# A change to a kernel

A Trainium2 kernel in Tile for eight cores. Each change is traced through the code before it is run; then its result is given, and at the end why.

## The inputs

From the reference program:

~~~python
D_MODEL = 1024
BATCH = 1
SEQ = 256
DEPTH = 2
PLE_DIM = 256
D_FF = 2752
M_HEADS = 4
M_HEAD_DIM = 256
M_WIDTH = M_HEADS * M_HEAD_DIM
M_CHUNK = 64
CONV_K = 4
A_Q_HEADS = 16
A_KV_HEADS = 4
A_HEAD_DIM = 64
A_GROUP = A_Q_HEADS // A_KV_HEADS
A_WIDTH = A_Q_HEADS * A_HEAD_DIM
A_KV_WIDTH = A_KV_HEADS * A_HEAD_DIM
WINDOW = 128
A_BLOCK = 128
EPS = 1e-6
N_IN = 4 * M_WIDTH + 2 * M_HEADS + A_WIDTH + 2 * A_KV_WIDTH + 2 * D_MODEL
kernel_name = "hybrid_mlstm_swa_macaron_ple"
_drawn_inputs = setup_float32
def setup_float32(seed: int = 0) -> dict:
    key = jax.random.key(0)
    ks = jax.random.split(key, 32)
    def w(k, fan_in, fan_out, scale=1.0):
        return jax.random.normal(k, (DEPTH, fan_in, fan_out), jnp.float32) * (scale * fan_in ** -0.5)
    def gain(k, n):
        return 1.0 + 0.05 * jax.random.normal(k, (DEPTH, n), jnp.float32)
    f_bias = jnp.linspace(3.0, 6.0, M_HEADS, dtype=jnp.float32)[None, :] + 0.1 * jax.random.normal(ks[10], (DEPTH, M_HEADS), jnp.float32)
    return {
        "x": jax.random.normal(ks[0], (BATCH, SEQ, D_MODEL), jnp.float32),
        "p": jax.random.normal(ks[1], (DEPTH, BATCH, SEQ, PLE_DIM), jnp.float32),
        "ffn1_norm": gain(ks[2], D_MODEL),
        "ffn1_w_gate": w(ks[3], D_MODEL, D_FF),
        "ffn1_w_up": w(ks[4], D_MODEL, D_FF),
        "ffn1_w_down": w(ks[5], D_FF, D_MODEL, 0.5),
        "mix_norm": gain(ks[6], D_MODEL),
        "w_in": w(ks[7], D_MODEL, N_IN),
        "m_conv_w": jax.random.normal(ks[8], (DEPTH, CONV_K, 2 * M_WIDTH), jnp.float32) * (CONV_K ** -0.5),
        "m_conv_b": 0.02 * jax.random.normal(ks[9], (DEPTH, 2 * M_WIDTH), jnp.float32),
        "m_igate_b": 0.1 * jax.random.normal(ks[11], (DEPTH, M_HEADS), jnp.float32),
        "m_fgate_b": f_bias,
        "m_out_norm": gain(ks[12], M_WIDTH),
        "a_q_norm": gain(ks[13], A_HEAD_DIM),
        "a_k_norm": gain(ks[14], A_HEAD_DIM),
        "a_sinks": 0.5 * jax.random.normal(ks[15], (DEPTH, A_Q_HEADS), jnp.float32),
        "w_branch_m": w(ks[16], M_WIDTH, D_MODEL),
        "w_branch_a": w(ks[17], A_WIDTH, D_MODEL),
        "w_out": w(ks[18], D_MODEL, D_MODEL, 0.5),
        "ffn2_norm": gain(ks[19], D_MODEL),
        "ffn2_w_gate": w(ks[20], D_MODEL, D_FF),
        "ffn2_w_up": w(ks[21], D_MODEL, D_FF),
        "ffn2_w_down": w(ks[22], D_FF, D_MODEL, 0.5),
        "ple_norm": gain(ks[23], D_MODEL),
        "ple_gate_w": w(ks[24], D_MODEL, D_MODEL),
        "ple_proj_w": w(ks[25], PLE_DIM, D_MODEL, 0.5),
    }
def setup_float32(seed=0):
    import zlib
    import numpy as np
    out = dict(_drawn_inputs(seed))
    spreads = {}
    factors = {'ffn1_norm': 3.786,
     'mix_norm': 3.174,
     'm_conv_b': 46.192,
     'm_igate_b': 200.0,
     'm_out_norm': 5.676,
     'a_q_norm': 8.0,
     'a_k_norm': 8.0,
     'a_sinks': 56.852,
     'ffn2_norm': 4.157,
     'ple_norm': 37.663}
    for name, (base, spread) in spreads.items():
        noise = np.random.default_rng([zlib.crc32(name.encode()), seed]).standard_normal(out[name].shape)
        drawn = base * np.exp(spread * noise) if base else spread * noise
        out[name] = __import__('jax').numpy.asarray(drawn.astype(out[name].dtype))
    for name, factor in factors.items():
        out[name] = (out[name] * factor).astype(out[name].dtype)
    return out
def setup_inputs():
    return {k: jnp.asarray(v).astype(jnp.bfloat16) for k, v in setup_float32(0).items()}
~~~

## The kernel

This version passes the check below. Parts that the changes do not touch are left out, as marked.

~~~python
import math
import concourse.bass as bass
from concourse import mybir
BF = mybir.dt.bfloat16
HF = mybir.dt.float16
F32 = mybir.dt.float32
AF = mybir.ActivationFunctionType
ALU = mybir.AluOpType
AX = mybir.AxisListType
GROUP = [list(range(8))]
ALL = ("core_a", "core_b", "hbm")
PAIR = ("core_a", "core_b")
P = 128
T = 256
KC = 8
EPS = 1e-6
HALF = (slice(0, 128), slice(128, 256))
def input_shard_spec():
    return {
        "ffn1_w_gate": (None, None, ALL),
        "ffn1_w_up": (None, None, ALL),
        "ffn1_w_down": (None, ALL, None),
# ... lines 23 to 38 left out
def kernel(tc, ins, outs):
    nc = tc.nc
    pid = nc.sync.partition_id()
    head = nc.sync.snap(pid // 2)
    with (
        tc.sbuf_pool(name="const", bufs=1) as cp,
        tc.sbuf_pool(name="wts", bufs=1) as wp,
        tc.sbuf_pool(name="exch", bufs=1) as xp,
        tc.sbuf_pool(name="work", bufs=2) as kp,
        tc.psum_pool(name="ps", bufs=1) as pp,
    ):
        Kernel(tc, nc, ins, outs, pid, head, cp, wp, xp, kp, pp).run()
class Kernel:
    def __init__(self, tc, nc, ins, outs, pid, head, cp, wp, xp, kp, pp):
        self.tc, self.nc, self.ins, self.outs = tc, nc, ins, outs
        self.pid, self.head = pid, head
        self.cp, self.wp, self.xp, self.kp, self.pp = cp, wp, xp, kp, pp
    def const(self, name, shape, dt):
        return self.cp.tile(shape, dt, name=name, tag=name)
    def work(self, name, shape, dt, bufs=2):
        if name in ("it", "ft", "ab", "lf", "nm"):
            return self.kp.tile(shape, dt, name=name, tag="rowf", bufs=3)
        if name in ("am", "d2", "hm", "ma", "mm", "tp", "pls", "gz"):
            return self.kp.tile(shape, dt, name=name, tag="f32", bufs=4)
        if name in ("hb", "ho"):
            return self.kp.tile(shape, dt, name=name, tag={"hb": "hg", "ho": "sq"}[name], bufs=2)
        if name in ("aqk", "ar", "tg", "asq", "qn", "act", "hmb", "ha", "mg", "e2"):
            bufs = 1
        return self.kp.tile(shape, dt, name=name, tag=name, bufs=bufs)
    def psA(self, name, dt=F32, shape=None):
        return self.pp.tile(shape or [P, 512], dt, name=name, tag="A", bufs=4)
    def psB(self, name, dt=F32, shape=None):
        return self.pp.tile(shape or [P, 512], dt, name=name, tag="B", bufs=3)
    def psS(self, name, dt=F32, shape=None):
        return self.pp.tile(shape or [P, 512], dt, name=name, tag="S", bufs=1)
# ... lines 74 to 103 left out
    def table(self, name):
        self.nc.scalar.preload_act_table_set({"silu": "silu_and_others", "ln": "natural_log_exp_and_others"}[name])
    def mm(self, *a, **k):
        self.last = self.nc.tensor.matmul(*a, **k)
        return self.last
    def warm(self, n):
        if n <= 0:
            return
        pw = self.psS("wm")
        for _ in range(n):
            self.nc.tensor.matmul(pw[:], self.wz[:, 0:P], self.wz[:], start=True, stop=True)
    def emit(self, gate):
        key, cost, fn = self.queue.pop(0)
        d = fn()
        if gate is not None:
            self.tc.add_manual_dep(d.ins, gate.ins.name, mybir.DependencyInfo(mybir.DependencyClass.Sync, mybir.DependencyReason.DATA), reason="weight load pacing")
        return cost
    def pump(self, us, gate=None):
        self.credit = min(self.credit + us, 6.0)
        while self.queue and self.credit > 0.5 * self.queue[0][1]:
            self.credit -= self.emit(gate or self.last)
    def need(self, nm, L):
        while any(q[0] == (nm, L) for q in self.queue):
            self.emit(self.last)
        return self.W[{"mix": "mix", "pps": "ple", "f1d": "f1", "f2d": "f2"}.get(nm[:3], nm), L]
    def plan(self):
        nc, ins = self.nc, self.ins
        pid, head = self.pid, self.head
        self.W, self.queue, self.credit = {}, [], 0.0
        W = self.W
        def lazy(key, name, shape, bufs=2):
            def get():
                d = W.setdefault(key, {})
                if name not in d:
                    d[name] = self.wtile(name, shape, bufs)
                return d[name]
            return get
        def add(key, cost, out, src):
            self.queue.append((key, cost, lambda: nc.sync.dma_start(out=out(), in_=src())))
        def ffn(L, nm, key):
            step = 4 if (key, L) == ("f1", 0) else 2
            key = (key, L)
            wg, wu, wd = lazy(key, "wg", [P, KC, 344]), lazy(key, "wu", [P, KC, 344]), lazy(key, "wd", [P, 3, 1024])
            for t, n in ((wg, "_w_gate"), (wu, "_w_up")):
                for k in range(0, KC, step):
                    add(key, 0.26 * step, lambda t=t, k=k: t()[:, k : k + step, :], lambda n=n, k=k: ins[nm + n][L].rearrange("(k p) f -> p k f", p=P)[:, k : k + step, :])
            d = ins[nm + "_w_down"]
# ... lines 151 to 156 left out
        def mix(L):
            key = ("mix", L)
            win = ins["w_in"]
            def sub(n):
                return ("mix" + n, L)
            def sl(s, t, c0, off, n, cost, ks=(0, 8)):
                add(sub(s), cost, lambda: t()[:, ks[0] : ks[1], c0 : c0 + n], lambda: win[L, :, bass.ds(off, n)].rearrange("(k p) f -> p k f", p=P)[:, ks[0] : ks[1], :])
            qk = lazy(key, "wqk", [P, KC, 256])
            for o in range(2):
                sl("qk", qk, o * P, pid * P + o * 1024, P, 1.4)
            aqk = lazy(key, "waqk", [P, KC, 256])
            sl("aqk", aqk, 0, pid * P + 4104, P, 1.4)
            t = lazy(key, "wifr", [P, KC, 8])
            add(sub("if"), 0.45, lambda: t()[:], lambda: win[L, :, 4096:4104].rearrange("(k p) f -> p k f", p=P))
            g = lazy(key, "wgt", [P, KC, 384])
            sl("aqj", aqk, 128, head * 64 + 5128, 64, 0.8)
            v = lazy(key, "wv", [P, KC, 320])
            for k in (0, 4):
                sl("v", v, 0, pid * P + 2048, P, 0.73, (k, k + 4))
# ... lines 176 to 178 left out
            for k in (0, 4):
                sl("o", g, 0, pid * P + 3072, P, 0.73, (k, k + 4))
            b = lazy(key, "wb", [P, 3, KC, P])
            half = ((0, 4), (4, 8))
            def br(o, n):
                for k, e in half:
                    add(sub("b"), 0.73, lambda k=k, e=e: b()[:, o, k:e], lambda k=k, e=e: ins[n][L].rearrange("(k p) f -> p k f", p=P)[:, k:e, :])
# ... lines 186 to 192 left out
        def ple(L):
            key = ("ple", L)
            wg, wp, pn = lazy(key, "wpg", [P, KC, P]), lazy(key, "wpp", [P, 2, P]), lazy(key, "pn", [P, 2, T])
            kp = ("pps", L)
            add(kp, 0.4, lambda: pn()[:], lambda: ins["p"][L, 0].rearrange("(a p) f -> p a f", p=P))
            add(kp, 0.4, lambda: wp()[:], lambda: ins["ple_proj_w"][L].rearrange("(k p) f -> p k f", p=P))
            def rest():
                for k in (0, 4):
                    add(key, 0.73, lambda k=k: wg()[:, k : k + 4], lambda k=k: ins["ple_gate_w"][L].rearrange("(k p) f -> p k f", p=P)[:, k : k + 4])
            return rest
        for L in range(2):
# ... lines 204 to 208 left out
    def share(self, L, name, shape, dt, init=None, bufs=1):
        key = (L, name)
        if key not in self.shared:
            t = self.work(name, shape, dt, bufs=bufs)
            if init is not None:
                init(t)
            self.shared[key] = t
        return self.shared[key]
# ... lines 217 to 259 left out
    def masks(self):
        nc = self.nc
        self.maskT = self.const("maskT", [P, P], BF)
        nc.gpsimd.memset(self.maskT[:], 0.0)
        nc.gpsimd.affine_select(self.maskT[:], self.maskT[:], pattern=[[1, P]], compare_op=ALU.is_ge, fill=-1e30, base=0, channel_multiplier=-1)
        self.maskA = self.const("maskA", [P, 2, P], BF)
        nc.gpsimd.memset(self.maskA[:], 0.0)
        nc.gpsimd.affine_select(self.maskA[:, 0, :], self.maskA[:, 0, :], pattern=[[1, P]], compare_op=ALU.is_gt, fill=-1e30, base=0, channel_multiplier=-1)
        nc.gpsimd.affine_select(self.maskA[:, 1, :], self.maskA[:, 1, :], pattern=[[-1, P]], compare_op=ALU.is_ge, fill=-1e30, base=0, channel_multiplier=1)
    def exchange_tiles(self):
        xp = self.xp
        n = 3
        self.hT = [xp.tile([P, KC, T], HF, name=f"hT{i}", tag=f"hT{i}") for i in range(n)]
        self.st = [xp.tile([8, T], BF, name=f"st{i}", tag=f"st{i}") for i in range(n)]
        self.a2a = [xp.tile([P, KC, T], HF, name=f"a2a{i}", tag=f"a2a{i}") for i in range(2)]
        self.hmG = xp.tile([P, KC, T], HF, name="hmG", tag="hmG")
        self.haG = xp.tile([P, KC, T], HF, name="haG", tag="haG")
        self.mgG = xp.tile([P, KC, T], HF, name="mgG", tag="mgG")
        self.qkG = xp.tile([P, 8, 2, T], HF, name="qkG", tag="qkG")
        self.outG = xp.tile([P, 2, KC, P], BF, name="outG", tag="outG")
        return [t[:] for t in [*self.hT, *self.st, *self.a2a, self.hmG, self.haG, self.mgG, self.qkG, self.outG]]
    def sem(self):
        s = self.cc.sems[self.sem_i]
        self.sem_i += 1
        return s
    def gather(self, dst, src, pat="R p f -> S p R f", **kw):
        s = self.sem()
        kw = kw or {"repeat": pat}
        inc = self.cc.remote_dma_broadcast_einops(dst, src, remote_sem=s, **kw)
        self.cc.wait_inc(s, inc, acquire=[dst])
    def load_x(self):
        nc = self.nc
        x = self.ins["x"]
        self.xa = self.kp.tile([P, 2, 1024], BF, name="xa", tag="dn", bufs=1)
        for a in range(2):
            nc.sync.dma_start(out=self.xa[:, a, :], in_=x[0, a * P : (a + 1) * P, :])
        self.xo = self.const("xo", [P, 2, P], BF)
        self.prow = self.const("prow", [10, P], BF)
        self.frow = self.const("frow", [8, P], BF)
        ins = self.ins
        nc.scalar.dma_start(out=self.frow[:], in_=ins["ffn1_norm"][0].rearrange("(k p) -> k p", p=P))
        self.crow = self.const("crow", [10, 2 * P], BF)
    def pool_params(self):
        nc, ins = self.nc, self.ins
        for i, n in enumerate(("mix_norm", "ffn2_norm", "ple_norm", "m_out_norm")):
            nc.gpsimd.dma_start(out=self.prow[2 + 2 * i : 4 + 2 * i, :], in_=ins[n][:, :])
        self.arow = self.const("arow", [4, P], BF)
        for i, n in enumerate(("a_q_norm", "a_k_norm")):
            nc.gpsimd.dma_start(out=self.arow[2 * i : 2 * i + 2, 0:64], in_=ins[n][:, :])
        self.sinkb = self.const("sink_b", [P, 4], BF)
        nc.gpsimd.dma_start(out=self.sinkb[:], in_=ins["a_sinks"][:, :].flatten()[None, :].to_broadcast([P, 4]))
        self.gbb = self.const("gb_b", [1, 4], BF)
        nc.gpsimd.dma_start(out=self.gbb[:, 0:2], in_=ins["m_igate_b"][:, :].rearrange("l o -> o l"))
        nc.gpsimd.dma_start(out=self.gbb[:, 2:4], in_=ins["m_fgate_b"][:, :].rearrange("l o -> o l"))
    def early_params(self):
        nc, ins = self.nc, self.ins
        nc.sync.dma_start(out=self.prow[0:2, :], in_=ins["ffn1_norm"][:, bass.ds(self.pid * P, P)])
        nc.sync.dma_start(out=self.xo[:], in_=ins["x"][0, :, bass.ds(self.pid * P, P)].rearrange("(a p) f -> p a f", p=P))
    def late_params(self):
        nc, ins = self.nc, self.ins
        for o in range(2):
            nc.sync.dma_start(out=self.crow[0:8, o * P : (o + 1) * P], in_=ins["m_conv_w"][:, :, bass.ds(self.pid * P + o * 1024, P)].rearrange("l j c -> (l j) c"))
            nc.sync.dma_start(out=self.crow[8:10, o * P : (o + 1) * P], in_=ins["m_conv_b"][:, bass.ds(self.pid * P + o * 1024, P)])
    def first_input(self):
        nc = self.nc
        xT = self.xT = self.hT[2]
        self.warm(7)
        self.gf = self.const("gf", [P, 8], F32)
        pw = self.psS("pgf", BF, [P, 8])
        nc.tensor.transpose(pw[:], self.frow[:], self.ident[0:8, 0:8])
        nc.vector.tensor_copy(self.gf[:], pw[:])
        self.xms = self.const("xms", [P, 2], F32)
        self.table("silu")
        junk = self.kp.tile([P, 1024], BF, name="junk", tag="sc", bufs=2)
        for a in range(2):
            nc.scalar.activation(junk[:], self.xa[:, a, :], AF.Square, scale=1.0 / 32, accum_out=self.xms[:, a : a + 1])
        for half in range(2):
            pt = self.psA("xtp", BF, [P, 4, T])
            for a in range(2):
                for k in range(4):
                    kk = half * 4 + k
                    nc.tensor.transpose(pt[:, k, a * P : (a + 1) * P], self.xa[:, a, kk * P : (kk + 1) * P], self.ident[:])
            for k in range(4):
                kk = half * 4 + k
                if kk in (4, 6):
                    nc.scalar.activation(xT[:, kk, :], pt[:, k, :], AF.Copy, scale=self.gf[:, kk : kk + 1])
                else:
                    nc.vector.tensor_scalar(xT[:, kk, :], pt[:, k, :], self.gf[:, kk : kk + 1], None, ALU.mult)
    def params_a(self):
        nc = self.nc
        pw = self.psB("pgp", BF, [P, 16])
        nc.tensor.transpose(pw[:, 0:10], self.prow[:], self.ident[0:10, 0:10])
        pt = self.psB("pt", BF, [P, T])
        for a in range(2):
            nc.tensor.transpose(pt[:, a * P : (a + 1) * P], self.xo[:, a, :], self.ident[:])
        self.gp = self.const("gp", [P, 10], F32)
        nc.vector.tensor_copy(self.gp[:], pw[:, 0:10])
        nc.vector.tensor_copy(self.h[:], pt[:])
        self.gph = self.const("gph", [P, 8], F32)
        nc.vector.tensor_scalar(self.gph[:], self.gp[:, 0:8], 0.5, None, ALU.mult)
    def params_b(self):
        nc = self.nc
        pc = self.psA("pcw", BF, [P, 2, 16])
        for i in range(2):
            nc.tensor.transpose(pc[:, i, 0:10], self.crow[:, i * P : (i + 1) * P], self.ident[0:10, 0:10])
        self.cwp = self.const("cwp", [P, 2, 10], F32)
        nc.vector.tensor_copy(self.cwp[:], pc[:, :, 0:10])
    def params_c(self):
        nc = self.nc
        pw = self.psS("pga", BF, [P, 16])
        nc.tensor.transpose(pw[:, 10:14], self.arow[:], self.ident[0:4, 0:4])
        self.ga = self.const("ga", [P, 4], F32)
        nc.vector.tensor_copy(self.ga[:], pw[:, 10:14])
        self.gaa = self.const("gaa", [64, 2], F32)
        nc.vector.tensor_tensor(self.gaa[:], self.ga[0:64, 0:2], self.ga[0:64, 2:4], ALU.mult)
    def pool_consts(self):
        nc = self.nc
        self.ghead = nc.gpsimd.snap(nc.gpsimd.partition_id() // 2)
        nc.gpsimd.tensor_copy(self.arow[:, 64:128], self.arow[:, 0:64])
        self.sink = self.const("sink", [P, 4], F32)
        nc.gpsimd.tensor_copy(self.sink[:], self.sinkb[:])
        self.nsink = self.const("nsink", [P, 4], F32)
        nc.gpsimd.tensor_scalar(self.nsink[:], self.sink[:], -1.0, None, ALU.mult)
        self.gb = self.const("gb", [1, 4], F32)
        nc.gpsimd.tensor_copy(self.gb[:], self.gbb[:])
    def conv_diag(self, L):
        nc = self.nc
        dg = self.wp.tile([P, 2, 4, P], BF, name="dg", tag="dg", bufs=1)
        for i in range(2):
            for j in range(4):
                nc.vector.tensor_scalar(dg[:, i, j, :], self.ident[:], self.cwp[:, i, 4 * L + j : 4 * L + j + 1], None, ALU.mult)
        return dg
    def wtile(self, name, shape, bufs):
        return self.wp.tile(shape, BF, name=name, tag=name, bufs=bufs)
    def pre_h(self, gi):
        if gi is None:
            return None
        hgp = self.work("hgp", [P, T], F32, bufs=1)
        self.nc.vector.tensor_scalar(hgp[:], self.h[:], self.gp[:, gi : gi + 1], None, ALU.mult)
        return hgp
    def send_h(self, x, src, hgp, gi):
        nc = self.nc
        ts = HALF[x]
        i = self.hi % 3
        hg = self.work("hg", [P, P], HF)
        self.hg = nc.vector.scalar_tensor_tensor(hg[:], src, self.gph[:, gi : gi + 1], hgp[:, ts], ALU.mult, ALU.add)
        self.gather(self.hT[i][:, :, ts], hg[:])
        nc.vector.scalar_tensor_tensor(self.h[:, ts], src, 0.5, self.h[:, ts], ALU.mult, ALU.add)
        sq = self.work("sq", [P, P], BF)
        self.sqi = nc.scalar.activation(sq[:], self.h[:, ts], AF.Square)
        self.hi += x
        return sq, i
    def send_st(self, x, sq):
        nc = self.nc
        ts = HALF[x]
        sq, i = sq
        ps = self.psS("pst", F32, [1, P])
        nc.tensor.matmul(ps[:], self.ones[:, 0:1], sq[:], start=True, stop=True)
        row = self.work("row", [1, P], BF)
        nc.scalar.activation(row[:], ps[:], AF.Copy)
        self.gather(self.st[i][:, ts], row[:], pat="R p f -> S (R p) f")
    def defer(self, x, sq):
        self.pend.append((x, sq))
    def flush(self):
        for x, sq in self.pend:
            self.send_st(x, sq)
        self.pend = []
    def recv(self):
        i = (self.hi - 1) % 3
        return self.hT[i], self.st[i]
    def rstd_col(self, x, st, k=1.0):
        nc = self.nc
        rcol = self.work("rcol", [P, 1], F32, bufs=4)
        vc = self.work("vc", [P, 1], F32)
        if st is None:
            nc.vector.tensor_scalar(vc[:], self.xms[:, x : x + 1], EPS, None, ALU.add)
        else:
            ps = self.psA("pcol", F32, [P, 1])
            self.mm(ps[:], st[:, HALF[x]], self.inv_d[:], start=True, stop=True)
            nc.vector.tensor_scalar(vc[:], ps[:], k, k * EPS, ALU.mult, ALU.add)
        nc.gpsimd.tensor_tensor(rcol[:], vc[:], self.nhalf[:, 0:1], ALU.pow)
        return rcol
    def rstd_from(self, ps, k):
        nc = self.nc
        rcol = self.work("rcol", [P, 1], F32, bufs=4)
        vc = self.work("vc", [P, 1], F32)
        nc.vector.tensor_scalar(vc[:], ps[:], k, k * EPS, ALU.mult, ALU.add)
        nc.gpsimd.tensor_tensor(rcol[:], vc[:], self.nhalf[:, 0:1], ALU.pow)
        return rcol
    def ffn(self, L, nm, gnext):
# ... lines 450 to 458 left out
        act = self.work("act", [P, 3, T], HF)
        def proj(wt, x, tag, pump, mid=None):
            ps = (self.psB if wt is wg else self.psA)(tag, F32, [P, 344])
            for k in range(KC):
                self.mm(ps[:], hT[:, k, HALF[x]], wt[:, k, :], start=(k == 0), stop=(k == 7))
                if k == 3:
                    if mid is not None:
                        mid()
                    if x == 0:
                        self.flush()
                    if (nm, L) != ("f1", 0):
                        self.pump(pump)
            return ps
        def glu(pg, pu, rcol):
            sg = self.work("sg", [P, 344], HF)
            nc.scalar.activation(sg[:], pg[:], AF.Silu, scale=rcol[:])
            at = self.work("t1", [P, 344], HF)
            nc.vector.scalar_tensor_tensor(at[:], pu[:], rcol[:], sg[:], ALU.mult, ALU.mult)
            return at
        def turn(x, at):
            ts = HALF[x]
            pt = self.psB("ptr", HF, [P, 3, P])
            for m in range(3):
                mw = 128 if m < 2 else 88
                nc.tensor.transpose(pt[0:mw, m, :], at[:, m * P : m * P + mw], self.identh[:])
            nc.vector.tensor_copy(act[:, 0:2, ts], pt[:, 0:2, :])
            nc.scalar.activation(act[0:88, 2, ts], pt[0:88, 2, :], AF.Copy)
        if nm == "f2":
            self.pump(2.1)
        pg0 = proj(wg, 0, "pgg", 2.1 if nm == "f1" else 0.0)
        rc = []
        pu0 = proj(wu, 0, "pgu", 2.0, lambda: rc.append(self.rstd_col(0, st)))
        r0 = rc[0]
        a0 = glu(pg0, pu0, r0)
        pg1 = proj(wg, 1, "pgg", 2.0)
        r1 = self.rstd_col(1, st)
        turn(0, a0)
        pu1 = proj(wu, 1, "pgu", 0.5 if nm == "f2" else 1.2)
        a1 = glu(pg1, pu1, r1)
        dn = self.work("dn", [P, 2, KC, P], HF, 1)
        wd = self.need(nm + "d", L)["wd"]
        def evac(x, c, pd, eng):
            out = dn[:, x, 4 * c : 4 * c + 4, :].rearrange("p a f -> p (a f)")
            if eng is nc.vector:
                return nc.vector.tensor_copy(out, pd[:])
            return nc.scalar.activation(out, pd[:], AF.Copy)
        if (nm, L) == ("f1", 0):
            self.pool_consts()
        for x in range(2):
            ts = HALF[x]
            pd = [self.psA(f"pd{i}", F32, [P, 512]) for i in range(2)]
            for c in range(2):
# ... lines 511 to 535 left out
        self.warm(2)
        self.hop("po", lambda x, k: (a2a[:, k, HALF[x]], self.identh[:]), hgp, gnext, pump=0.73 if nm == "f1" else 0.0)
    def hop(self, name, operands, hgp, gnext, late=False, pump=0.0):
        sq, sq0 = None, None
        for x in range(2):
            po = self.psB(name, F32, [P, P])
            for k in range(KC):
                lhs, rhs = operands(x, k)
                self.mm(po[:], lhs, rhs, start=(k == 0), stop=(k == 7))
# ... lines 545 to 555 left out
    def prep_mix(self, L):
        nc = self.nc
        self.need("mixif", L)
        self.need("mixaqk", L)
        w = self.need("mixaqj", L)
        head = self.ghead
        nc.gpsimd.memset(w["waqk"][:, :, 192:256], 0.0)
        for i in range(2):
            nc.gpsimd.tensor_copy(w["waqk"][:, :, 192 + 32 * i : 193 + 32 * i], w["wifr"][:, :, bass.ds(head + 4 * i, 1)])
    def mix(self, L, gnext):
        nc = self.nc
        hT, st = self.recv()
        w = self.need("mixaqk", L)
        Ls = slice(L, L + 1)
        W = lambda n, s, d, b=2: self.work(n, s, d, bufs=b)
        z = W("z", [P, 2, T + 3], HF, 1)
# ... lines 572 to 580 left out
        tg = W("tg", [P, 3, T], HF)
        def proj(ps, wt, c0, ks=range(KC)):
            for k in ks:
                self.mm(ps, wt[:, k, c0 : c0 + P], hT[:, k, :], start=(k == 0), stop=(k == 7))
        def gmm(i, ps):
            pg = ps("pg3", F32, [P, T])
            proj(pg[:], w["wgt"], i * P)
            return pg
        def gmu(i, pg):
            nc.vector.tensor_tensor(gz[:, i, :], pg[:], R[:], ALU.mult)
        def gev(i):
            nc.scalar.activation(tg[:, i, :], gz[:, i, :], AF.Tanh, scale=0.5)
        self.need("mixqk", L)
        pzs = [self.psB("pz", F32, [P, T]) for i in range(2)]
        paq = [None, None]
        rcol = W("rcol2", [P, 2], F32)
        vc = W("vc2", [P, 2], F32)
        asq = W("asq", [P, 2, T], BF)
        qn = W("qn", [64, 2, T], HF)
        R = W("R", [P, T], F32, 1)
        def part(ps, wt, c0, x, ks=range(KC)):
            for k in ks:
                self.mm(ps[:, HALF[x]], wt[:, k, c0 : c0 + P], hT[:, k, HALF[x]], start=(k == 0), stop=(k == 7))
        def stat(x):
            pcol = self.psA("pcol", F32, [P, 1])
            self.mm(pcol[:], st[:, HALF[x]], self.inv_d[:], start=True, stop=True)
            nc.vector.tensor_scalar(vc[:, x : x + 1], pcol[:], EPS, None, ALU.add)
        def rsq(x):
            nc.gpsimd.tensor_tensor(rcol[:, x : x + 1], vc[:, x : x + 1], self.nhalf[:, 0:1], ALU.pow)
        def spread(x):
            self.mm(pr[:, HALF[x]], rcol[:, x : x + 1].to_broadcast([P, P]), self.identf[:], start=True, stop=True)
        self.prep_mix(L)
        part(pzs[0], w["wqk"], 0, 0)
        stat(0)
        self.flush()
        rsq(0)
        dg = self.conv_diag(L)
        part(pzs[1], w["wqk"], P, 0)
        self.credit = 0.0
        self.pump(5.0 - 0.8 * L, self.sqi)
        part(pzs[0], w["wqk"], 0, 1)
        stat(1)
        rsq(1)
        pr = self.psS("pr", F32, [P, T])
        spread(0)
        hgp = self.pre_h(gnext)
        part(pzs[1], w["wqk"], P, 1)
        zc = W("zc", [P, 2, T], F32, 1)
        for i in range(2):
            nc.vector.tensor_copy(zc[:, i, :], pzs[i][:])
        paq = [self.psA("paq", F32, [P, T]) for i in range(2)]
        for k in range(KC):
            self.mm(paq[1][:], w["waqk"][:, k, P : 2 * P], hT[:, k, :], start=(k == 0), stop=(k == 7))
            if k == 3:
                spread(1)
        nc.scalar.activation(asq[:, 1, :], paq[1][:], AF.Square)
        for i in range(2):
            nc.vector.tensor_tensor(z[:, i, 3 : 3 + T], zc[:, i, :], pr[:], ALU.mult)
        nc.scalar.activation(R[:], pr[:], AF.Copy)
        ift = W("ift", [33, T], F32, 1)
        nc.vector.tensor_tensor(ift[:], paq[1][64:97, :], R[64:97], ALU.mult)
        self.need("mixv", L)
        ft = W("ft", [1, T], F32)
        nc.vector.tensor_scalar(ft[:], ift[32:33, :], self.gb[:, 2 + L : 3 + L], None, ALU.add)
        ab = W("ab", [1, T], F32)
        nc.vector.scalar_tensor_tensor(ab[:], ft[:], -1.0, ft[:], ALU.mult, ALU.max)
        nc.vector.tensor_scalar(ft[:], ft[:], 0.0, None, ALU.min)
        nc.vector.tensor_scalar(ift[0:1, :], ift[0:1, :], self.gb[:, Ls], None, ALU.add)
        for i in range(2):
            pcv = self.psB("pcv", F32, [P, T])
            for j in range(4):
                self.mm(pcv[:], dg[:, i, j, :], z[:, i, j : j + T], start=(j == 0), stop=(j == 3))
            nc.scalar.activation(qk[:, i, :], pcv[:], AF.Silu, bias=self.cb(L, i))
        proj(paq[0][:], w["waqk"], 0)
        for e in range(2):
            es = slice(e * 64, (e + 1) * 64)
            nc.vector.tensor_tensor(qn[:, e, :], paq[0][es, :], R[es, :], ALU.mult)
        qsq = W("qsq", [64, 2, T], BF, 1)
        nc.vector.tensor_tensor(qsq[:], qn[:], qn[:], ALU.mult)
        if L == 0:
            self.params_c()
        kr = W("kr", [64, T], F32, 1)
        nc.vector.tensor_scalar(kr[:], paq[1][0:64, :], self.gaa[:, Ls], None, ALU.mult)
        pss = self.psB("pss", F32, [P, T])
        self.mm(pss[:], self.eps8[:], st[:], start=True, stop=False)
        self.mm(pss[:], self.blk[:], asq[:, 1, :], start=False, stop=True)
        self.pump(3.5)
        self.table("ln")
        self.gather(self.qkG[:].rearrange("p r i t -> p r (i t)"), qk[:].rearrange("p i t -> p (i t)"))
        nc.scalar.activation(ab[:], ab[:], AF.Exp, scale=-1.0)
        nc.scalar.activation(ab[:], ab[:], AF.Ln, bias=1.0)
        def vproj(a):
            pv = self.psB("pv", F32, [P, 320])
            for k in range(KC):
                self.mm(pv[:], hT[:, k, HALF[a]], w["wv"][:, k, :], start=(k == 0), stop=(k == 7))
            return pv
        pvs = [vproj(0)]
        ar = W("ar", [64, T], F32)
        nc.scalar.activation(ar[:], pss[0:64, :], AF.Ln, bias=self.eps2[0:64, :])
        nc.scalar.activation(ar[:], ar[:], AF.Exp, scale=-0.5)
        nc.scalar.activation(v[:, 0, :], pvs[0][:], AF.Copy, scale=rcol[:, 0:1])
        prq = self.psS("prq", F32, [P, 2, 2])
        for a in range(2):
            for e in range(2):
                self.mm(prq[:, a, e : e + 1], qsq[:, e, HALF[a]], self.blk[0:64, 0:1], start=True, stop=True, skip_group_check=True)
        rq = W("rq", [P, 2, 2], F32)
        nc.scalar.activation(rq[:], prq[:], AF.Ln, bias=self.epsc[:])
        nc.scalar.activation(rq[:], rq[:], AF.Exp, scale=-0.5, bias=self.lnsc[:])
        nrq = W("nrq", [P, 2, 2], F32)
        self.pump(1.5)
        pscs = []
        def psc_mask(a):
            psc = self.psA("psc", F32, [P, 2, (a + 1) * P])
            pscs.append(psc)
            mk = self.maskA[:, 1 - a : 2, :]
            for e in range(2):
                self.mm(psc[:, e, :], self.ident[:], mk, start=(e == 0), stop=False, skip_group_check=True)
        pG = self.psA("pG", F32, [P, 3, P])
        for i in (0, 2):
            self.mm(pG[:, i, :], self.ident[:], self.maskT[:], start=(i == 0), stop=False, skip_group_check=True)
        psc_mask(0)
        psc_mask(1)
        pvs.append(vproj(1))
        nc.scalar.activation(v[:, 1, :], pvs[1][:], AF.Copy, scale=rcol[:, 1:2])
        self.pump(2.0)
        nc.vector.tensor_tensor_scan(rB[:], ft[:], ab[:], 0.0, ALU.add, ALU.subtract)
        nc.vector.tensor_tensor(rcm[0:1, :], ift[0:1, :], rB[:], ALU.subtract)
        nc.vector.tensor_tensor_scan(rgo[32:33, :], self.onerow[:], rcm[0:1, :], 0.0, ALU.mult, ALU.max)
        nc.gpsimd.tensor_tensor(kn[:], kr[:], ar[:], ALU.mult)
        nc.gpsimd.tensor_scalar(nrq[:], rq[:], -1.0, None, ALU.mult)
        nm = W("nm", [1, T], F32)
        nc.gpsimd.tensor_copy(nm[:], rgo[32:33, :])
        nc.gpsimd.tensor_tensor(nm[:], nm[:], rB[:], ALU.add)
        nc.gpsimd.tensor_scalar(nm[:], nm[:], -28.0, None, ALU.max)
        def psc_mm(a):
            for e in range(2):
                self.mm(pscs[a][:, e, :], qn[:, e, HALF[a]], kn[:, 0 : (a + 1) * P], start=False, stop=True, skip_group_check=True)
        psc_mm(0)
        psc_mm(1)
        for i, (a, b) in enumerate(((0, 0), (0, 1), (1, 1))):
            self.mm(pG[:, i, :], rcm[:, HALF[a]], rgo[:, HALF[b]], start=False, stop=True, skip_group_check=True)
        pSs, Pms = [], []
        for x in range(2):
            pS = self.psB("pS", F32, [P, 2, P])
            for j in range(x + 1):
                self.mm(pS[:, j, :], qk[:, 1, HALF[j]], qk[:, 0, HALF[x]], start=(j == 0), stop=False, skip_group_check=True)
            pSs.append(pS)
        mate = bass.ds(self.mate, 1)
        for x in range(2):
            for j in range(x + 1):
                self.mm(pSs[x][:, j, :], self.qkG[:, mate, 1, HALF[j]].squeeze(1), self.qkG[:, mate, 0, HALF[x]].squeeze(1), start=False, stop=True, skip_group_check=True)
        self.need("mixo", L)
        scs = {}
        def soft(a):
            nk = a + 1
            psc = pscs[a]
            mx = W("mx", [P, 2], F32)
            nc.vector.tensor_reduce(mx[:], psc[:], AX.X, ALU.max)
            cols = slice(2 * L, 2 * L + 2)
            nmx = W("nmx", [P, 2], F32)
            for e in range(2):
                nc.vector.scalar_tensor_tensor(nmx[:, e : e + 1], mx[:, e : e + 1], nrq[:, a, e : e + 1], self.nsink[:, 2 * L + e : 2 * L + e + 1], ALU.mult, ALU.min)
            es_ = W("es_", [P, 2], F32)
            nc.vector.tensor_tensor(es_[:], self.sink[:, cols], nmx[:], ALU.add)
            pe = W("pe", [P, 2, nk * P], HF)
            rs = W("rs", [P, 2], F32)
            scs[a] = (nk, pe, rs, es_)
            softs[a] = (psc, nmx)
        softs = {}
        def soft_exp(a, e):
            nk, pe, rs, es_ = scs[a]
            psc, nmx = softs[a]
            nc.scalar.activation(pe[:, e, :], psc[:, e, :], AF.Exp, bias=nmx[:, e : e + 1], scale=rq[:, a, e : e + 1], accum_out=rs[:, e : e + 1])
        def soft_sink(a):
            es_ = scs[a][3]
            nc.scalar.activation(es_[:], es_[:], AF.Exp)
        soft(0)
        soft_exp(0, 0)
        soft_exp(0, 1)
        soft(1)
        am = W("am3", [P, 3, P], F32, 1)
        nc.scalar.activation(am[:], pG[:], AF.Exp)
        soft_sink(0)
        e2 = W("e2", [1, T], BF)
        nc.scalar.activation(e2[:], nm[:], AF.Exp, scale=-2.0, bias=self.lneps[:])
        self.pump(2.0)
        for x in range(2):
            Pm = W("Pm", [P, 2, P], HF)
            nc.vector.scalar_tensor_tensor(Pm[:, 0 : x + 1, :], pSs[x][:, 0 : x + 1, :], 0.0625, am[:, x : 2 * x + 1, :], ALU.mult, ALU.mult)
            Pms.append(Pm)
        pTs = {}
        def probs(a):
            nk, pe, rs, es_ = scs[a]
            dr = W("dr", [P, 2, P], HF)
            for e in range(2):
                nc.vector.tensor_scalar(dr[:, e, :], self.identh[:], rs[:, e : e + 1], None, ALU.mult)
            pTs[a] = (nk, pe, dr)
        def probs_tr(a):
            nk, pe, dr = pTs[a]
            ptp = [ps("ptp", F32, [P, 2, P]) for ps in (self.psB, self.psA)]
            for e in range(2):
                for n in range(nk):
                    self.mm(ptp[e][:, n, :], pe[:, e, n * P : (n + 1) * P], dr[:, e, :], start=(n == 0), stop=(n == a), skip_group_check=True)
            pTs[a] = (nk, ptp)
        def probs_out(a):
            nk, ptp = pTs[a]
            pT = W("pT", [P, 2, 2, P], HF)
            if a == 0:
                for e in range(2):
                    nc.vector.tensor_copy(pT[:, e, 0, :], ptp[e][:, 0, :])
            else:
                nc.vector.tensor_copy(pT[:, 0], ptp[0][:])
                nc.scalar.activation(pT[:, 1], ptp[1][:], AF.Copy)
            pTs[a] = (nk, pT)
        soft_exp(1, 0)
        pg0 = self.psB("pg3", F32, [P, T])
        proj(pg0[:], w["wgt"], 0, range(4))
        hms, sqns, d2s, pns = [], [], [], []
        for x in range(2):
            Pm = Pms[x]
            pn = self.psA("pn", F32, [P, 3, P])
            for i in range(3):
                for j in range(x + 1):
                    lhs = v[:, j, i * P : (i + 1) * P] if i < 2 else self.ones[:]
                    self.mm(pn[:, i, :], lhs, Pm[:, j, :], start=(j == 0), stop=(j == x))
            sqn = W("sqn", [P, 2, P], BF)
            nc.scalar.activation(sqn[:], pn[:, 0:2, :], AF.Square, scale=1.0 / 16)
            d2 = W("d2", [P, P], F32)
            nc.scalar.activation(d2[:], pn[:, 2, :], AF.Square, scale=1e-3)
            pns.append(pn)
            sqns.append(sqn)
            d2s.append(d2)
        proj(pg0[:], w["wgt"], 0, range(4, KC))
        nc.vector.tensor_tensor(gz[:, 0, :], pg0[:], R[:], ALU.mult)
        soft_exp(1, 1)
        eo = W("eo", [P, T], F32, 1)
        nc.scalar.activation(eo[:], gz[:, 0, :], AF.Exp, scale=-1.0)
        nc.scalar.activation(eo[:], eo[:], AF.Ln, bias=1.0)
        soft_sink(1)
        hmb = W("hmb", [P, 2, P], HF)
        for x in range(2):
            pq = self.psB("pq", F32, [P, 2, P])
            self.mm(pq[:, 1, :], self.onerowb[:], e2[:, HALF[x]], start=True, stop=True, skip_group_check=True)
            for i in range(2):
                self.mm(pq[:, 0, :], self.ones[:], sqns[x][:, i, :], start=False, stop=(i == 1), skip_group_check=True)
            d2 = d2s[x]
            nc.vector.tensor_tensor(d2[:], d2[:], pq[:, 1, :], ALU.max)
            nc.vector.scalar_tensor_tensor(d2[:], d2[:], 1e-19, pq[:, 0, :], ALU.max, ALU.add)
            nc.scalar.activation(d2[:], d2[:], AF.Ln)
            if x == 0:
                nc.scalar.activation(eo[:], eo[:], AF.Exp, scale=-1.0)
            nc.scalar.activation(d2[:], d2[:], AF.Exp, scale=-0.5)
        self.rs_fin(*scs[0][2:])
        probs(0)
        self.table("silu")
        self.need("mixg", L)
        pg2 = gmm(2, self.psA)
        probs_tr(0)
        pg1 = gmm(1, self.psB)
        ha = W("ha", [P, 2, P], HF)
        def hm_mul(x):
            hm1 = W("hm1", [P, P], F32)
            nc.vector.scalar_tensor_tensor(hm1[:], pns[x][:, 0, :], self.gp[:, 8 + L : 9 + L], eo[:, HALF[x]], ALU.mult, ALU.mult)
            hms.append(hm1)
        def attend(a):
            nk, pT = pTs[a]
            pha = self.psB("pha", F32, [P, P])
            for e in range(2):
                for n in range(nk):
                    self.mm(pha[e * 64 : (e + 1) * 64, :], v[:, n, 256:320], pT[:, e, n, :], start=(n == 0), stop=(n == nk - 1))
            return pha
        def ha_out(a, pha):
            self.hag = nc.vector.tensor_copy(ha[:, a, :], pha[:])
            self.gather(self.haG[:, :, HALF[a]], ha[:, a, :])
        def bm(x):
            pm = self.psB("pm", F32, [P, P])
            for k in range(KC):
                self.mm(pm[:], w["wb"][:, 0, k, :], self.hmG[:, k, HALF[x]], start=(k == 0), stop=(k == 7))
            return pm
        probs_out(0)
        hm_mul(0)
        hm_mul(1)
        pha = attend(0)
        ptl = self.ple_tr(L)
        self.hm_out(0, hmb, hms[0], d2s[0])
        self.hm_out(1, hmb, hms[1], d2s[1])
        ha_out(0, pha)
        self.rs_fin(*scs[1][2:])
        probs(1)
        self.need("mixb", L)
        self.warm(3)
        probs_tr(1)
        probs_out(1)
        gmu(1, pg1)
        pms = [bm(0)]
        pha = attend(1)
        pms.append(bm(1))
        gmu(2, pg2)
        gev(1)
        gev(2)
        ha_out(1, pha)
        self.credit = 0.0
        self.pump(1.0, self.hag)
        mms = []
        for x in range(2):
            mm = W("mm", [P, P], F32)
            nc.vector.scalar_tensor_tensor(mm[:], tg[:, 1, HALF[x]], 1.0, pms[x][:], ALU.add, ALU.mult)
            mms.append(mm)
        plT = self.kp.tile([P, 2, T], BF, name="plT", tag="asq", bufs=1)
        nc.vector.tensor_copy(plT[:], ptl[:])
        mg = W("mg", [P, 2, P], HF)
        for x in range(2):
            ts = HALF[x]
            pa = self.psB("pa", F32, [P, P])
            for k in range(KC):
                self.mm(pa[:], w["wb"][:, 1, k, :], self.haG[:, k, ts], start=(k == 0), stop=(k == 7))
            ma = W("ma", [P, P], F32)
            self.warm(2 - 2 * x)
            nc.vector.scalar_tensor_tensor(ma[:], tg[:, 2, ts], 1.0, pa[:], ALU.add, ALU.mult)
            mgi = nc.vector.tensor_tensor(mg[:, x, :], mms[x][:], ma[:], ALU.add)
            self.gather(self.mgG[:, :, ts], mg[:, x, :])
            self.credit = 0.0
            self.pump(0.5, mgi)
        self.ple_proj(L, plT)
        self.warm(2)
        self.hop("po2", lambda x, k: (w["wb"][:, 2, k, :], self.mgG[:, k, HALF[x]]), hgp, gnext, True, 0.5)
    def rs_fin(self, rs, es_):
        self.nc.vector.tensor_tensor(rs[:], rs[:], es_[:], ALU.add)
        self.nc.vector.reciprocal(rs[:], rs[:])
    def hm_out(self, x, hmb, hm1, d2):
        self.nc.vector.tensor_tensor(hmb[:, x, :], hm1[:], d2[:], ALU.mult)
        self.gather(self.hmG[:, :, HALF[x]], hmb[:, x, :])
    def cb(self, L, i):
        return self.cwp[:, i, 8 + L : 9 + L]
    def ple_tr(self, L):
        nc = self.nc
        w = self.need("pps", L)
        wp, pn = w["wpp"], w["pn"]
        ptp = self.psA("pltp", BF, [P, 2, T])
        for f in range(2):
            for a in range(2):
                nc.tensor.transpose(ptp[:, f, a * P : (a + 1) * P], pn[:, a, f * P : (f + 1) * P], self.ident[:])
        return ptp
    def ple_proj(self, L, pT):
        nc = self.nc
        wp = self.W["ple", L]["wpp"]
        pl = self.psB("pl", F32, [P, 2, P])
        for x in range(2):
            for f in range(2):
                self.mm(pl[:, x, :], pT[:, f, HALF[x]], wp[:, f, :], start=(f == 0), stop=(f == 1))
        pls = self.pls = self.kp.tile([P, 2, P], HF, name="plsb", tag="plsb", bufs=1)
        nc.vector.tensor_copy(pls[:], pl[:])
    def ple(self, L, gnext):
# ... lines 934 to 937 left out
        pgs = [None, None]
        def proj(x, ks):
            if ks[0] == 0:
                pgs[x] = self.psB("plg", F32, [P, P])
            for k in ks:
                self.mm(pgs[x][:], hT[:, k, HALF[x]], wg[:, k, :], start=(k == 0), stop=(k == 7))
        def turn(t2):
            pt = self.psB("ptl", HF, [P, P])
            nc.tensor.transpose(pt[:], t2[:], self.identh[:])
            return pt
        def squash(x, rcol):
            tp = self.work("tp", [P, P], F32)
            nc.scalar.activation(tp[:], pgs[x][:], AF.Tanh, scale=rcol[:])
            return tp
        def mix(x, tp):
            t2 = self.work("t2", [P, P], HF if gnext is not None else F32)
            nc.vector.scalar_tensor_tensor(t2[:], tp[:], 1.0, pls[:, x, :], ALU.add, ALU.mult)
            return t2
        proj(0, range(0, 4))
        r0 = self.rstd_col(0, st, 4.0)
        proj(0, range(4, 8))
        self.flush()
        hgp = self.pre_h(gnext)
        t0 = mix(0, squash(0, r0))
        if gnext is None:
            pht = self.psA("pht", F32, [P, 2, P])
            for x in range(2):
                nc.tensor.transpose(pht[:, x, :], self.h[:, HALF[x]], self.identf[:])
        self.warm(1)
        proj(1, range(0, 4))
        if gnext is None:
            r1 = self.rstd_col(1, st, 4.0)
            proj(1, range(4, 8))
            self.finish(0, t0, pht)
            self.finish(1, mix(1, squash(1, r1)), pht)
            return
        p0 = turn(t0)
        ps1 = self.psA("pcol", F32, [P, 1])
        self.mm(ps1[:], st[:, HALF[1]], self.inv_d[:], start=True, stop=True)
        proj(1, range(4, 8))
        tp1 = squash(1, self.rstd_from(ps1, 4.0))
        s0 = self.send_h(0, p0[:], hgp, gnext)
# ... lines 980 to 986 left out
    def finish(self, x, t2, pht):
        nc = self.nc
        ho = self.work("ho", [P, P], BF)
        nc.vector.scalar_tensor_tensor(ho[:], t2[:], 0.5, pht[:, x, :], ALU.mult, ALU.add)
        self.gather(self.outG[:, x, :, :], ho[:])
        nc.sync.dma_start(out=self.outs[0][0, HALF[x], :], in_=self.outG[:, x, :, :].rearrange("p r f -> p (r f)"))
~~~

## The check

Each version is built for the chip and then run in the instruction-level simulator with its race detector on. The run must end, and the outputs must be finite and agree with the reference within bounds. A version can fail by a data race, a semaphore race, a deadlock, NaN or inf, wrong values, a read of memory that it has not written, or a refusal by the build. The simulator fills memory that was never written with NaN and refuses most reads of bytes that still belong to an earlier tile. Tile gives a tile its slot at its first write; tiles of one tag take their slots in the order in which the code first writes them, while other ready work may be reordered; a deadlock over slots is found when the kernel is built.

## Change 1, to the kernel above

~~~diff
--- before.py
+++ after.py
@@ -366,7 +366,7 @@
         nc.vector.tensor_copy(self.cwp[:], pc[:, :, 0:10])
     def params_c(self):
         nc = self.nc
-        pw = self.psS("pga", BF, [P, 16])
+        pw = self.psB("pga", BF, [P, 16])
         nc.tensor.transpose(pw[:, 10:14], self.arow[:], self.ident[0:4, 0:4])
         self.ga = self.const("ga", [P, 4], F32)
         nc.vector.tensor_copy(self.ga[:], pw[:, 10:14])
@@ -633,10 +633,14 @@
             self.mm(paq[1][:], w["waqk"][:, k, P : 2 * P], hT[:, k, :], start=(k == 0), stop=(k == 7))
             if k == 3:
                 spread(1)
+        if L == 0:
+            self.params_c()
         nc.scalar.activation(asq[:, 1, :], paq[1][:], AF.Square)
         for i in range(2):
             nc.vector.tensor_tensor(z[:, i, 3 : 3 + T], zc[:, i, :], pr[:], ALU.mult)
         nc.scalar.activation(R[:], pr[:], AF.Copy)
+        kr = W("kr", [64, T], F32, 1)
+        nc.scalar.activation(kr[:], paq[1][0:64, :], AF.Copy, scale=self.gaa[:, Ls])
         ift = W("ift", [33, T], F32, 1)
         nc.vector.tensor_tensor(ift[:], paq[1][64:97, :], R[64:97], ALU.mult)
         self.need("mixv", L)
@@ -657,10 +661,6 @@
             nc.vector.tensor_tensor(qn[:, e, :], paq[0][es, :], R[es, :], ALU.mult)
         qsq = W("qsq", [64, 2, T], BF, 1)
         nc.vector.tensor_tensor(qsq[:], qn[:], qn[:], ALU.mult)
-        if L == 0:
-            self.params_c()
-        kr = W("kr", [64, T], F32, 1)
-        nc.vector.tensor_scalar(kr[:], paq[1][0:64, :], self.gaa[:, Ls], None, ALU.mult)
         pss = self.psB("pss", F32, [P, T])
         self.mm(pss[:], self.eps8[:], st[:], start=True, stop=False)
         self.mm(pss[:], self.blk[:], asq[:, 1, :], start=False, stop=True)
@@ -754,13 +754,10 @@
         def soft_sink(a):
             es_ = scs[a][3]
             nc.scalar.activation(es_[:], es_[:], AF.Exp)
+        am = W("am3", [P, 3, P], F32, 1)
+        nc.scalar.activation(am[:], pG[:], AF.Exp)
         soft(0)
         soft_exp(0, 0)
-        soft_exp(0, 1)
-        soft(1)
-        am = W("am3", [P, 3, P], F32, 1)
-        nc.scalar.activation(am[:], pG[:], AF.Exp)
-        soft_sink(0)
         e2 = W("e2", [1, T], BF)
         nc.scalar.activation(e2[:], nm[:], AF.Exp, scale=-2.0, bias=self.lneps[:])
         self.pump(2.0)
@@ -768,6 +765,7 @@
             Pm = W("Pm", [P, 2, P], HF)
             nc.vector.scalar_tensor_tensor(Pm[:, 0 : x + 1, :], pSs[x][:, 0 : x + 1, :], 0.0625, am[:, x : 2 * x + 1, :], ALU.mult, ALU.mult)
             Pms.append(Pm)
+        soft(1)
         pTs = {}
         def probs(a):
             nk, pe, rs, es_ = scs[a]
@@ -792,9 +790,12 @@
                 nc.vector.tensor_copy(pT[:, 0], ptp[0][:])
                 nc.scalar.activation(pT[:, 1], ptp[1][:], AF.Copy)
             pTs[a] = (nk, pT)
-        soft_exp(1, 0)
+        def hm_mul(x):
+            hm1 = W("hm1", [P, P], F32)
+            nc.vector.scalar_tensor_tensor(hm1[:], pns[x][:, 0, :], self.gp[:, 8 + L : 9 + L], eo[:, HALF[x]], ALU.mult, ALU.mult)
+            hms.append(hm1)
         pg0 = self.psB("pg3", F32, [P, T])
-        proj(pg0[:], w["wgt"], 0, range(4))
+        proj(pg0[:], w["wgt"], 0, range(3))
         hms, sqns, d2s, pns = [], [], [], []
         for x in range(2):
             Pm = Pms[x]
@@ -810,13 +811,12 @@
             pns.append(pn)
             sqns.append(sqn)
             d2s.append(d2)
-        proj(pg0[:], w["wgt"], 0, range(4, KC))
+        proj(pg0[:], w["wgt"], 0, range(3, KC))
         nc.vector.tensor_tensor(gz[:, 0, :], pg0[:], R[:], ALU.mult)
-        soft_exp(1, 1)
+        soft_exp(0, 1)
         eo = W("eo", [P, T], F32, 1)
         nc.scalar.activation(eo[:], gz[:, 0, :], AF.Exp, scale=-1.0)
         nc.scalar.activation(eo[:], eo[:], AF.Ln, bias=1.0)
-        soft_sink(1)
         hmb = W("hmb", [P, 2, P], HF)
         for x in range(2):
             pq = self.psB("pq", F32, [P, 2, P])
@@ -830,6 +830,14 @@
             if x == 0:
                 nc.scalar.activation(eo[:], eo[:], AF.Exp, scale=-1.0)
             nc.scalar.activation(d2[:], d2[:], AF.Exp, scale=-0.5)
+        soft_sink(0)
+        soft_exp(1, 0)
+        soft_exp(1, 1)
+        soft_sink(1)
+        hm_mul(0)
+        hm_mul(1)
+        self.hm_out(0, hmb, hms[0], d2s[0])
+        self.hm_out(1, hmb, hms[1], d2s[1])
         self.rs_fin(*scs[0][2:])
         probs(0)
         self.table("silu")
@@ -838,10 +846,6 @@
         probs_tr(0)
         pg1 = gmm(1, self.psB)
         ha = W("ha", [P, 2, P], HF)
-        def hm_mul(x):
-            hm1 = W("hm1", [P, P], F32)
-            nc.vector.scalar_tensor_tensor(hm1[:], pns[x][:, 0, :], self.gp[:, 8 + L : 9 + L], eo[:, HALF[x]], ALU.mult, ALU.mult)
-            hms.append(hm1)
         def attend(a):
             nk, pT = pTs[a]
             pha = self.psB("pha", F32, [P, P])
@@ -858,12 +862,8 @@
                 self.mm(pm[:], w["wb"][:, 0, k, :], self.hmG[:, k, HALF[x]], start=(k == 0), stop=(k == 7))
             return pm
         probs_out(0)
-        hm_mul(0)
-        hm_mul(1)
         pha = attend(0)
         ptl = self.ple_tr(L)
-        self.hm_out(0, hmb, hms[0], d2s[0])
-        self.hm_out(1, hmb, hms[1], d2s[1])
         ha_out(0, pha)
         self.rs_fin(*scs[1][2:])
         probs(1)
~~~

### Trace

1. The diff, hunk by hunk.
 - `params_c`: `pga` goes from tag S (1 slot) to tag B (3 slots).
 - `mix`, after the `paq[1]` loop: `params_c()` for L = 0 moves up. `kr` moves up and becomes a ScalarE Copy with `scale=self.gaa[:, Ls]`.
 - The old `params_c` and `kr` lines go.
 - `am` moves before `soft(0)`; `soft_exp(0, 1)`, `soft(1)` and `soft_sink(0)` leave that spot.
 - `soft(1)` follows the `Pm` loop.
 - `soft_exp(1, 0)` leaves; `hm_mul` is defined earlier; the `pg0` split becomes 3 + 5.
 - `soft_exp(0, 1)` now precedes `eo`; `soft_sink(1)` leaves.
 - The sinks, `soft_exp(1, *)`, `hm_mul` and `hm_out` follow the `pq` loop, and their old places are deleted.

2. Does `pga` find a B slot? In L = 0 the first writes in tag B run pz0, pz1, pga, pcv0, pcv1, pss. The two pz tiles hold two slots. The third belonged to an earlier tile, whose readers precede this code. `pga` is freed by `tensor_copy(self.ga[:], pw[:, 10:14])`. pcv0 needs any freed slot, and pz0 is freed by the `zc` copy, which stands before `params_c`. No reader of pz or pga waits for pcv, so there is no cycle. Tag S loses one tile: pr, then prq.

3. Is every byte of `pga` that is read also written? The transpose writes columns 10:14 and the copy reads 10:14. Four bf16 columns start at byte 20, a whole number of aligned words, which suits the Trainium skill's PSUM page on 2-byte transposes. `arow` gets columns 0:64 from DMAs and 64:128 in `pool_consts()`, called in the first FFN, before `mix`. `gaa` is written by `params_c` before `kr` reads it; L = 1 reuses it with column 1.

4. Is the new `kr` legal and equal? Input `paq[1][0:64, :]` is F32 PSUM, 64 partitions from 0; scale is [64, 1] F32; output is [64, 256] F32 SBUF. The ScalarE page gives func(scale * in + bias), so Copy yields the old product. `paq[1]` is complete, since its k = 7 matmul precedes. VectorE reads the same bank for `ift`; Tile serialises same-bank pairs of two engines. ScalarE waits on `gaa`, which needs TensorE, VectorE and the early `arow`, none of which waits on a later ScalarE instruction.

5. Tag A, four slots, first writes from paq1 on: paq1, paq0, pG, psc0, psc1, pn0, pn1, pg2, ptp, pltp, ptp.
 - psc1 needs a slot such as paq1's, whose last reader `kr` is now earlier.
 - pn0 can take paq0's, after `qn`.
 - pn1 takes pG's, after `am`, which is now earlier on ScalarE.
 - pg2 needs psc0, psc1 or a pn. psc0's last reader, `soft_exp(0, 1)`, is traced before pg2 and needs only `soft(0)`.
 - ptp and pltp follow; psc1 ends at `soft_exp(1, 1)`, and pn0 and pn1 at `hm_mul`, all traced before pg2.
 Every release precedes its claimant and waits on nothing later.

6. Does the 3 + 5 split keep the sum? `range(3)` gives k = 0, 1, 2 with start at 0; `range(3, KC)` gives 3 to 7 with stop at 7. The pn groups between them lie in A banks, so their start flags clear no bits of pg0. Tag B goes pS0, pS1, pg0, then pq0 and pq1 after the `Pm` reads, as previously.

7. Softmax pieces. For a = 0: `soft`, exp e = 0, exp e = 1, sink, then `rs_fin`. For a = 1: `soft(1)`, both exps, sink, then the later `rs_fin`. Each occurs once; both `rs` columns are written before the add. `pe`, `rs`, `es_`, `mx` and `nmx` have two slots for two live tiles. All Exp calls stay between `table("ln")` and `table("silu")`.

8. `hm_mul` early: is `eo` final? Its last Exp runs in the x == 0 trip of the `pq` loop. `hms` and `pns` are bound before the call. `hm1` has two slots for two tiles. `d2s[0]` and `d2s[1]` have had their Ln and Exp before `hm_out`. Tag f32 releases d2 sooner.

9. Could the earlier gather overwrite `hmG` while another core still reads it? Gather order stays hm0, hm1, ha0, ha1, so the semaphore indices are unchanged. An L = 1 sender has consumed all cores' L = 1 qkG pieces through the acquire. Each such piece follows that core's L = 0 `bm` through `mm`, `mg` and the hop. No hm send depends on the sender's later `mixg` load, so the moved sends put cores in no ring of waits. Which queue carries `wait_inc` is not printed.

10. `am` early needs the final pG matmuls, traced before it; the `Pm` products read it afterwards. Parts of `mix` are left out, with the creation of `gz`, `v` and `rB`; the diff leaves those lines alone.

11. Weighing: no fault was found. The riskiest new access is `kr` reading `gaa` on ScalarE, closed by the moved `self.params_c()` before it. The tag-A rotation is closed by `soft_exp(0, 1)` standing before pg2. The forecast is a pass.

Verdict before the run: it passes the check (chance of passing: 88 in 100).

### Result

The version passed the check.

## Why change 1 passed

A near version deadlocked:

~~~text
concourse.bass_interp.DeadlockException: Deadlock detected!
Tile pga_535 (needed by I-536, InstMatmult from kernel.py::370) is waiting for a slot of tag 'S' of pool 'ps' (bufs=1); all of that tag's slots are held by pr_509.
If the tiles on a line above must be live at the same time, raise bufs= for their tag or give some of them another tag.
Core 0, ins I-538, InstTensorCopy from kernel.py::372 deadlocked waiting for instruction I-536, InstMatmult from kernel.py::370 to complete in instruction I-538
Core 0, ins I-540, InstTensorTensor from kernel.py::374 deadlocked waiting for instruction I-538, InstTensorCopy from kernel.py::372 to complete in instruction I-540
[cut]
~~~

From that version to this one:

~~~diff
--- before.py
+++ after.py
@@ -367,5 +367,5 @@
     def params_c(self):
         nc = self.nc
-        pw = self.psS("pga", BF, [P, 16])
+        pw = self.psB("pga", BF, [P, 16])
         nc.tensor.transpose(pw[:, 10:14], self.arow[:], self.ident[0:4, 0:4])
         self.ga = self.const("ga", [P, 4], F32)
~~~

The place most easily broken is the slot of `pga`. After the change `params_c()` stands in `mix` before the readers of `pr`: the two `z` products, and `nc.scalar.activation(R[:], pr[:], AF.Copy)`. The near version kept `pw = self.psS("pga", BF, [P, 16])`. Tag S has one slot and `pr` holds it, so its message says `pga_535` waits for tag 'S', "all of that tag's slots are held by pr_509".

The readers of `pr` come later in the code. The likely closing edge, which the cut message does not print, is VectorE: it is held at `nc.vector.tensor_copy(self.ga[:], pw[:, 10:14])` and then at the product into `gaa` (the printed I-538 and I-540, behind the transpose I-536), and both stand ahead of the `z` products in code order. ScalarE does not close the ring in code order, since its copy to `R` stands before `kr`, which is the instruction that needs `gaa`.

`pw = self.psB("pga", BF, [P, 16])` removes the wait on `pr`. Tag B has three slots; two hold the `pz` tiles, and the third's earlier tile is read before this point. In the starting kernel tag S was safe because `params_c()` stood after the `z` products and the copy to `R`.

On a chip. No chip run of this version is shown, and a pass in the simulator leaves that open.

The trace in hindsight. The forecast was right. Step 2 decided it: it counts three B slots, two for `pz`, and notes that tag S loses a tile. It did not spell out that tag S would have locked against `pr` at the new place. Step 9 is loose where it says "An L = 1 sender has consumed all cores' L = 1 qkG pieces": the acquire binds readers of `qkG`, and the scores read just the `mate` slice, but `hm_out` data descends from those reads, which wait for the whole count. Its doubt about the queue of `wait_inc` is moot, since by default that call executes nothing and holds no engine. The pass also settles, for the simulator, the tag A rotation of step 5 and the early `kr` of step 4. Step 5 is wrong to call `kr` the last reader of `paq1`: after the change `ift` reads `paq[1][64:97, :]` later in code order, but `ift` also stands before `psc1`, so the rotation holds. Step 10 rested partly on left-out lines.

To carry over. When a block that takes a tile from a one-slot PSUM tag is moved earlier, list the readers of the tile then holding that slot. If any of them comes after the moved block in code order and is held behind an instruction that needs the new tile, give the new tile a tag with a slot that is free there, or leave the block after those readers.
